# A change to a kernel

A Trainium2 kernel in raw Bass for eight cores. Each change is traced through the code before it is run; then its result is given, and at the end why.

## The inputs

From the reference program:

~~~python
D_MODEL = 2048
BATCH = 4
SEQ = 2048
DEPTH = 1
DEC_BATCH = 32
DEC_SEQ = 16
PAST_LEN = 4096
CHUNK = 64
Q_BLOCK = 128
EPS = 1e-6
MLA_HEADS = 8
Q_LORA = 512
KV_LORA = 512
NOPE_DIM = 128
ROPE_DIM = 64
V_DIM = 128
ROPE_THETA = 10000.0
MLA_SCALE = (NOPE_DIM + ROPE_DIM) ** -0.5
GLA_HEADS = 4
GLA_DK = 128
GLA_DV = 256
GATE_RANK = 16
GATE_TAU = 16.0
MLA_WIDTH = MLA_HEADS * V_DIM
GLA_WIDTH = GLA_HEADS * GLA_DV
MIX_WIDTH = MLA_WIDTH + GLA_WIDTH
IN_SPLITS = (Q_LORA, KV_LORA, ROPE_DIM, GLA_HEADS * GLA_DK, GLA_HEADS * GLA_DK, GLA_WIDTH, GATE_RANK, GLA_WIDTH)
D_IN = Q_LORA + KV_LORA + ROPE_DIM + 2 * GLA_HEADS * GLA_DK + GLA_WIDTH + GATE_RANK + GLA_WIDTH
D_FF = -(-8 * D_MODEL // (3 * 256)) * 256
PLE_DIM = 256
def setup_inputs(seed: int = 0) -> dict:
    key = jax.random.key(seed)
    ks = jax.random.split(key, 32)
    def nrm(k, shape, scale):
        return jax.random.normal(k, shape, jnp.float32) * scale
    def gain(k, n):
        return 1.0 + 0.05 * jax.random.normal(k, (DEPTH, n), jnp.float32)
    return {
        "x_prompt": nrm(ks[0], (BATCH, SEQ, D_MODEL), 1.0),
        "x_sample": nrm(ks[1], (DEC_BATCH, DEC_SEQ, D_MODEL), 1.0),
        "cache_ckv": nrm(ks[2], (DEPTH, DEC_BATCH, PAST_LEN, KV_LORA), 1.0),
        "cache_krope": nrm(ks[3], (DEPTH, DEC_BATCH, PAST_LEN, ROPE_DIM), 1.0),
        "state_gla": nrm(ks[4], (DEPTH, DEC_BATCH, GLA_HEADS, GLA_DK, GLA_DV), 2.0),
        "p_prompt": nrm(ks[5], (DEPTH, BATCH, SEQ, PLE_DIM), 1.0),
        "p_sample": nrm(ks[6], (DEPTH, DEC_BATCH, DEC_SEQ, PLE_DIM), 1.0),
        "g_pre_mix": gain(ks[7], D_MODEL),
        "w_in": nrm(ks[8], (DEPTH, D_MODEL, D_IN), D_MODEL ** -0.5),
        "g_q": gain(ks[9], Q_LORA),
        "w_uq": nrm(ks[10], (DEPTH, Q_LORA, MLA_HEADS * (NOPE_DIM + ROPE_DIM)), Q_LORA ** -0.5),
        "w_uk": nrm(ks[11], (DEPTH, KV_LORA, MLA_HEADS, NOPE_DIM), KV_LORA ** -0.5),
        "g_kv": gain(ks[12], KV_LORA),
        "w_ga": nrm(ks[13], (DEPTH, GATE_RANK, GLA_HEADS * GLA_DK), GATE_RANK ** -0.5),
        "b_ga": nrm(ks[14], (DEPTH, GLA_HEADS * GLA_DK), 0.1),
        "w_uv": nrm(ks[15], (DEPTH, KV_LORA, MLA_HEADS, V_DIM), KV_LORA ** -0.5),
        "g_gla": gain(ks[16], GLA_DV),
        "w_out": nrm(ks[17], (DEPTH, MIX_WIDTH, D_MODEL), MIX_WIDTH ** -0.5),
        "g_post_mix": gain(ks[18], D_MODEL),
        "g_pre_ffn": gain(ks[19], D_MODEL),
        "w_gate": nrm(ks[20], (DEPTH, D_MODEL, D_FF), D_MODEL ** -0.5),
        "w_up": nrm(ks[21], (DEPTH, D_MODEL, D_FF), D_MODEL ** -0.5),
        "w_down": nrm(ks[22], (DEPTH, D_FF, D_MODEL), D_FF ** -0.5),
        "g_post_ffn": gain(ks[23], D_MODEL),
        "w_ple": nrm(ks[24], (DEPTH, PLE_DIM, D_MODEL), PLE_DIM ** -0.5),
        "w_ple_gate": nrm(ks[25], (DEPTH, D_MODEL, D_MODEL), D_MODEL ** -0.5),
    }
~~~

## The kernel

This version passes the check below. Parts that the changes do not touch are left out, as marked.

~~~python
import numpy as np
import concourse.bass as bass
import concourse.mybir as mybir
from concourse.bass_utils import run_bass_kernel_spmd
from contextlib import ExitStack
F32 = mybir.dt.float32
BF16 = mybir.dt.bfloat16
AF = mybir.ActivationFunctionType
ALU = mybir.AluOpType
D = 2048
NOWN = 1088
NNAT = 2112
# ... lines 13 to 17 left out
LINE = 64
class Arena:
# ... lines 20 to 23 left out
    def at(self, off, shape, dt):
        es = 2 if dt == BF16 else 4
        n = int(np.prod(shape))
        nb = (n * es + LINE - 1) // LINE * LINE
        assert off % LINE == 0 and off + nb <= self.nbytes, (off, nb)
        ap = self.t[:, off // 4:(off + nb) // 4]
# ... lines 30 to 36 left out
        self.end = off + nb
# ... lines 38 to 44 left out
class ConstPack:
# ... lines 46 to 49 left out
    def add(self, name, arr):
# ... lines 51 to 54 left out
        self.cols.append(a)
        self.n += arr.shape[1]
    def pack(self):
        return np.ascontiguousarray(np.concatenate(self.cols, axis=1))
# ... lines 59 to 63 left out
def build_consts(p):
# ... lines 65 to 70 left out
    cb.add("ident", np.eye(128))
# ... lines 72 to 75 left out
    cb.add("ind3", np.concatenate([u >= 0, u < 64, u >= 64], axis=1) / 16)
# ... lines 77 to 85 left out
    ropek = np.concatenate([c, c, -s, s], axis=1).reshape(17, 128, 128).transpose(1, 0, 2).reshape(128, 17 * 128)
# ... lines 87 to 89 left out
    ropeq[0:64, 0:NOWN] = np.concatenate([c, c], axis=1).T
    ropeq[0:64, NOWN:] = np.concatenate([-s, s], axis=1).T
    return cf, cb, np.ascontiguousarray(ropek), ropeq
def build_program(cf_off, cf_n, cb_off, cb_n):
# ... lines 94 to 134 left out
    with ExitStack() as st:
        sem = lambda name: st.enter_context(nc.semaphore(name))
        sems = lambda name, n: [sem(f"{name}{i}") for i in range(n)]
        A = Arena(nc, st, 207 * 1024)
        bank_t = [st.enter_context(nc.psum_tensor(f"ps{i}", [128, 512], F32)) for i in range(8)]
        PS = [b[:, :] for b in bank_t]
        PSB = [b[:, :].bitcast(BF16) for b in bank_t]
# ... lines 142 to 146 left out
        D_RING = D_X + 95744
# ... lines 148 to 153 left out
        ckvT = A.alloc((4, NNAT), BF16)
        kgT = A.alloc((NNAT,), BF16)
# ... lines 156 to 165 left out
        ident = lambda T: cbv("ident", T, 0, T)
# ... lines 167 to 180 left out
        a_self, d_self = sem("act_step"), sem("dve_step")
# ... lines 182 to 188 left out
        def dve_step(inst):
            n_self["dve"] += 1
            inst.then_inc(d_self, 1)
            return n_self["dve"]
# ... lines 193 to 259 left out
        def keys_transposed(e, G):
# ... lines 261 to 264 left out
            for j in range(ns):
                i = e.transpose(out=PSB[7][0:80, j * 128:j * 128 + T], in_=kgb_r[G % 2][0:T, j, :], identity=ident(T))
# ... lines 267 to 326 left out
        def pa_act(e):
# ... lines 328 to 339 left out
            for G, (s0, ns, T) in enumerate(GRP):
# ... lines 341 to 347 left out
                if G < 4:
                    k = act_step(e.copy(out=lnv[:, 2 * G * 128:(2 * G + 2) * 128].rearrange("p (a t) -> p a t", t=128),
                               in_=rb.rearrange("p (a two t) -> p a two t", two=2, t=128)[:, :, 1, :]))
                else:
                    k = act_step(e.copy(out=lnv[:, 1024:1088], in_=rb))
                e.wait_ge(a_self, k)
                e.activation(out=rb, in_=rb, func=AF.Exp, scale=-0.5).then_inc(s_rb, 1)
# ... lines 355 to 364 left out
                e.activation(out=fnc[:, 0:w], in_=fnc[:, 0:w], func=AF.Exp, scale=-0.5).then_inc(s_fn, 1)
                for m in range(4):
                    e.wait_ge(s_cfd, 4 * G + m + 1)
                    e.copy(out=ckvT[:, m, s0 * 128:s0 * 128 + w], in_=cf_r[G % 2][m][:, 0:w]).then_inc(s_cb2, 1)
        def pa_dve(e):
            def gains(G, lo, hi):
                for s in range(GRP[G][0] + lo, GRP[G][0] + hi):
# ... lines 372 to 378 left out
            e.memset(kgT[64:96, :], 1.0).then_inc(s_init, 1)
# ... lines 380 to 382 left out
            for G, (s0, ns, T) in enumerate(GRP):
# ... lines 384 to 391 left out
                k = dve_step(e.tensor_copy(out=fnc[:, 0:w], in_=PS[5][:, 0:w]))
# ... lines 393 to 406 left out
                k = dve_step(e.tensor_copy(out=rcol[0:T, s0:s0 + ns], in_=PS[6][0:T, 400:400 + ns]))
# ... lines 408 to 413 left out
                for j in range(ns):
# ... lines 415 to 421 left out
                    k = dve_step(e.scalar_tensor_tensor(out=rts[0:T, j, 32:64], in0=P[:, 0:32], scalar=r, in1=tab[:, 96:128],
# ... lines 423 to 425 left out
                k = dve_step(e.tensor_tensor(out=krf[0:T, 0:ns, :], in0=rtc[0:T, 0:ns, :], in1=rts[0:T, 0:ns, :], op=ALU.add))
# ... lines 427 to 429 left out
                e.tensor_copy(out=kgT[0:80, s0 * 128:s0 * 128 + w], in_=PSB[7][0:80, 0:w]).then_inc(s_kgT, 1)
# ... lines 431 to 455 left out
        for s in range(17):
# ... lines 457 to 459 left out
            if own(s):
                PR.append(("q", s))
# ... lines 462 to 506 left out
        def g_pe(e):
# ... lines 508 to 514 left out
            def gate(s):
# ... lines 516 to 519 left out
                e.matmul(PS[3][0:T, :], lhsT=kgT[64:81, s * 128:s * 128 + T], rhs=WGA[64:81, :], start=True, stop=True,
# ... lines 521 to 542 left out
            def turn_qk(s):
# ... lines 544 to 548 left out
                for x, part in enumerate((kt_r[s % 2], qt)):
                    for h in range(4):
                        c = (x * 4 + h) * T
                        i = e.transpose(out=PSB[5][:, c:c + T], in_=part[0:T, h * 128:(h + 1) * 128], identity=ident(T))
# ... lines 553 to 594 left out
            def update(s, lo=0, hi=None):
# ... lines 596 to 598 left out
                for i_ in range(lo, n_up(s) if hi is None else hi):
                    ring_wait(e, ("u", s, i_))
                    for h in (2 * (i_ % 2), 2 * (i_ % 2) + 1):
                        l = kt_r[s % 2][0:T, h * 128:(h + 1) * 128] if s < 16 else khm[0:T, i_ // 2, h * 128:(h + 1) * 128]
                        i = e.matmul(pbank(("u", s, i_))[:, h % 2 * 256:(h % 2 + 1) * 256], lhsT=l,
# ... lines 604 to 661 left out
        def g_act(e):
            def gate(s):
# ... lines 664 to 669 left out
                k = act_step(e.activation(out=ab[0:T, :], in_=ab[0:T, :], func=AF.Exp, scale=-1.0))
                e.wait_ge(a_self, k)
                e.activation(out=ab[0:T, :], in_=ab[0:T, :], func=AF.Ln, bias=1.0).then_inc(s_ln, 1)
            def decay(s):
# ... lines 674 to 677 left out
                i = e.activation(out=E2[0:T, :], in_=d, func=AF.Exp, scale=1.0 if s % 2 == 0 and s < 16 else -1.0)
                if own(s):
                    if s > 1:
                        e.wait_ge(s_qt, n_own(s) - 1)
                    i = e.activation(out=E1[0:T, :], in_=d, func=AF.Exp)
                if s == 16:
                    i = e.activation(out=E3[0:T, :], in_=PS[6][0:T, :], func=AF.Exp)
# ... lines 685 to 690 left out
                e.activation(out=eb_r[s % 2][:, 0:12 if s < 16 else 16], in_=PS[3][:, 0:12 if s < 16 else 16],
                             func=AF.Exp).then_inc(s_eb, 1)
# ... lines 693 to 697 left out
            def turned(s):
# ... lines 699 to 702 left out
                e.copy(out=kq[:, 0:w], in_=PSB[5][:, 0:w]).then_inc(s_kq, 1)
# ... lines 704 to 719 left out
            def out_rms(s):
# ... lines 721 to 724 left out
                e.activation(out=rso[:, 0:w], in_=rso[:, 0:w], func=AF.Exp, scale=-0.5).then_inc(s_rso, 1)
# ... lines 726 to 755 left out
        def g_dve(e):
            def gate(s):
# ... lines 758 to 761 left out
                k = dve_step(e.scalar_tensor_tensor(out=la[0:T, :], in0=PS[3][0:T, :], scalar=0.0, in1=ab[0:T, :], op0=ALU.min,
                                                    op1=ALU.subtract))
                e.wait_ge(d_self, k)
                k = dve_step(e.tensor_copy(out=lah[0:T, :], in_=la[0:T, :]))
                e.wait_ge(d_self, k)
                e.tensor_tensor(out=lal[0:T, :], in0=la[0:T, :], in1=lah[0:T, :], op=ALU.subtract).then_inc(s_la, 1)
            def k_decay(s):
# ... lines 769 to 777 left out
                k = dve_step(e.tensor_scalar(out=rcm[0:T, :], in0=cfv("rowm_s", T), scalar1=rcol[0:T, s:s + 1], scalar2=None,
# ... lines 779 to 806 left out
            def state_add(s, lo=0, hi=None):
                e.wait_ge(s_eb, s + 1)
                for i_ in range(lo, n_up(s) if hi is None else hi):
                    key = ("u", s, i_)
                    e.wait_ge(s_p, p_at[key] + 1)
                    if i_ == 0 and s >= 1:
                        e.wait_ge(s_S, n_S(s - 1, 1))
                    if s < 16 and i_ == 0:
# ... lines 815 to 818 left out
                    if s == 16 and i_ % 2 == 0:
                        e.wait_ge(s_sm[i_ // 2], 16)
                    for h in (2 * (i_ % 2), 2 * (i_ % 2) + 1):
                        if s < 16:
                            S_f, c = Sst, 3 * h + (1 if own(s) else 0)
                        else:
                            S_f, c = Ssm[i_ // 2], 4 * h + i_ // 2
# ... lines 826 to 872 left out
        q_nopeT = A.at(wk_at, (8, NOWN), BF16)
        q_ropeT = A.at(wk_at + 17408, (8, NOWN), BF16)
# ... lines 875 to 916 left out
        def own_latents(e, lo, hi):
            for v in range(lo, hi):
# ... lines 919 to 934 left out
        def own_squares(e, lo, hi):
            for v in range(lo, hi):
# ... lines 937 to 939 left out
                if m == 0:
# ... lines 941 to 943 left out
                    e.activation(out=vv[:, 0:N], in_=lnv[:, t0:t0 + N], func=AF.Exp).then_inc(s_rsq, 1)
                e.activation(out=sqb[:, m, 0:N], in_=pbank(("c", v))[:, 0:N], func=AF.Square).then_inc(s_bf, 1)
        def own_rms(e, gi):
# ... lines 947 to 950 left out
            e.activation(out=fq[:, 0:N], in_=fq[:, 0:N], func=AF.Exp, scale=-0.5).then_inc(s_cqr, 1)
        def own_copies(e, lo, hi):
            for v in range(lo, hi):
# ... lines 954 to 1008 left out
        def q_act(e):
            e.wait_ge(s_rsq, 3)
            e.activation(out=rsq, in_=lnv, func=AF.Exp, scale=-0.5).then_inc(s_rsq, 1)
# ... lines 1012 to 1017 left out
            for n in range(24):
                t0, N = OG[n // 8]
                e.wait_ge(s_p, p_at[("n", n)] + 1)
                e.copy(out=q_nopeT[:, n % 8, t0:t0 + N], in_=pbank(("n", n))[:, 0:N]).then_inc(s_bf, 1)
        def q_dve(e):
            def r_scale(v):
                t0, N = OG[v % 3]
                e.wait_ge(s_p, p_at[("r", v)] + 1)
                if v >= 2:
                    e.wait_ge(s_silr, v - 1)
                e.tensor_tensor(out=tr_r[v % 2][:, 0:N], in0=pbank(("r", v))[:, 0:N], in1=rsq[:, t0:t0 + N],
                                op=ALU.mult).then_inc(s_tr2, 1)
            own_var(e, 2)
            own_normed(e, 2)
            e.wait_ge(s_rsq, 4)
            e.wait_ge(s_mx, 9)
            r_scale(0)
            for v in range(24):
                f, (t0, N) = v // 3, OG[v % 3]
                if v < 23:
                    r_scale(v + 1)
                e.wait_ge(s_silr, v + 1)
                m = mixT[:, 8 + f, t0:t0 + N]
                e.scalar_tensor_tensor(out=m, in0=sgb_r[v % 2][:, 0:N], scalar=GV[:, 36 + f % 2:37 + f % 2], in1=m,
                                       op0=ALU.mult, op1=ALU.mult).then_inc(s_rg, 1)
            e.wait_ge(s_rope, 32)
            e.wait_ge(s_cqn, 3)
            for n in range(24):
                gi, h = n // 8, n % 8
                t0, N = OG[gi]
                e.wait_ge(s_px, n + 1)
                px, pxr = PS[4 + n % 2 * 2][0:64, 0:N], PS[5 + n % 2 * 2][0:64, 0:N]
                ta, tb = ta_r[n % 2]
                if n >= 2:
                    e.wait_ge(s_qr, n - 1)
                dve_step(e.tensor_tensor(out=ta[0:64, 0:N], in0=px, in1=ROPQ[0:64, 0, t0:t0 + N], op=ALU.mult))
                k = dve_step(e.tensor_tensor(out=tb[0:64, 0:N], in0=pxr, in1=ROPQ[0:64, 1, t0:t0 + N], op=ALU.mult))
                e.wait_ge(d_self, k)
                e.tensor_tensor(out=q_ropeT[0:64, h, t0:t0 + N], in0=ta[0:64, 0:N], in1=tb[0:64, 0:N],
                                op=ALU.add).then_inc(s_qr, 1)
        q_end = wk_at + 34816
        A.top = XT0
        WUK = A.alloc((4, 1024), BF16)
        WUV = A.alloc((4, 1024), BF16)
        K_r = A.ring(2, (2048,), BF16)
        V_r = A.ring(2, (16, 128), BF16)
        ctok_r = A.ring(4, (4, 512), BF16)
        ct_at = A.top
        cT_r = A.ring(3, (4, 512), BF16)
        WUKT = A.at(ct_at, (8, 512), BF16)
        assert A.top <= D_RING - 1024
        krT_r = [A.at(D_RING - 1024, (512,), BF16), A.at(q_end, (512,), BF16)]
        A.top = D_RING + 14 * 4096
        krT_r.append(A.alloc((512,), BF16))
        P_r = A.ring(4, (512,), BF16)
        rl = A.alloc((512,), F32)
        q_s = A.alloc((4, 4, 128), BF16)
        q_m = A.alloc((4, 128), BF16)
        ckvn = A.alloc((512,), BF16)
        Ps_r = A.ring(2, (512,), BF16)
        Pn = A.alloc((4, 64), BF16)
        pTs_r = A.ring(2, (512,), BF16)
        acc = A.alloc((512,), F32)
# ... lines 1081 to 1086 stand in the diff
        is_masked = lambda a, s: s % 2 == 1 and s // 2 >= 4 * (a % 2)
        n_masked = lambda t: sum(1 for x in SETS[:t + 1] if is_masked(*x))
        q_cols = lambda a, s: slice(a % 2 * 512 + lo_of(a, s), a % 2 * 512 + 512)
        def expand_after(a, s):
            return s // 2 if a % 2 == 1 and s % 2 == 1 and a < 15 else None
        def step_after(a, s):
            x = 5 * (a // 2)
            x += 0 if a % 2 == 0 and s == 7 else (1 + s // 4 if a % 2 == 1 and s % 4 == 3 else 100)
            return x if x < 39 else None
        NG = 36
        W_SLOT = [0, 10, 11, 12, 13, 1, 2, 3, 6, 7, 8, 4, 5, 9, 14, 15]
# ... lines 1098 to 1108 stand in the diff
            if x is not None:
                if 0 <= x - 1 < NG:
                    ring_use.append(("S", x - 1))
                if 0 <= x - 2 < NG:
                    tr_use.append(("PT", x - 2))
                if x >= 11 and (x - 11) % 9 == 0:
                    tr_use.append(("OT", (x - 11) // 9))
        v_at = {k: v for v, k in enumerate(ring_use)}
        u_at = {k: u for u, k in enumerate(tr_use)}
        s_wuk, s_wuv, s_wukt = sem("wuk_loaded"), sem("wuv_loaded"), sem("wukT_loaded")
        s_qlat, s_qs, s_qm = sem("qlat_done"), sem("qlat_ready"), sem("q_new_ready")
        s_ex, s_exK, s_exV = sem("expanded"), sem("K_ready"), sem("V_ready")
        s_sc, s_exp, s_msk, s_pv, s_fin = sem("scores_done"), sem("exp_ready"), sem("masked"), sem("pv_done"), sem("mla_mixed")
        s_ct, s_T, s_tA, s_tD = sems("cache_loaded", 4), sem("transposed"), sem("trans_copied_act"), sem("trans_copied_dve")
        s_cT = sems("cacheT_loaded", 3)
        s_ssc, s_nb, s_sP, s_al = sem("smp_scores_done"), sem("smp_max_ready"), sem("smp_exp_ready"), sem("smp_alpha_ready")
# ... lines 1125 to 1133 stand in the diff
                e.wait_ge(s_sP, k[1] + 1)
            elif k[2] < 4:
                e.wait_ge(s_exK, 4 * k[1] + k[2] + 1)
            else:
                e.wait_ge(s_exV, 4 * k[1] + k[2] - 3)
        def trans_ready(e, u):
            e.wait_ge(s_tA if u % 2 == 0 else s_tD, u // 2 + 1)
        def c_pool(e):
            e.wait_ge(s_rg, 24)
            e.wait_ge(s_gst, 80)
            e.dma_start(out=WUKT, in_=w_ukT.rearrange("p (h c) -> p h c", c=512)).then_inc(s_wukt, 16)
            e.dma_start(out=WUK, in_=w_uk.rearrange("(k p) n -> p k n", p=128)).then_inc(s_wuk, 16)
            e.dma_start(out=WUV, in_=w_uv.rearrange("(k p) n -> p k n", p=128)).then_inc(s_wuv, 16)
            for c in range(32):
                if c == 0:
                    e.wait_ge(s_qlat, 4)
                if c >= 3:
                    e.wait_ge(s_ssc, g_of(c - 3) + 1)
                e.dma_start(out=cT_r[c % 3], in_=c_ft[c].rearrange("p (k t) -> p k t", k=4)).then_inc(s_cT[c % 3], 16)
                e.dma_start(out=krT_r[c % 3][0:64, :], in_=c_rt[c]).then_inc(s_cT[c % 3], 16)
                if c >= 4:
                    e.wait_ge(s_pvs, g_of(c - 4) + 1)
                e.dma_start(out=ctok_r[c % 4], in_=c_tok[c].rearrange("p (r n) -> p r n", r=4)).then_inc(s_ct[c % 4], 16)
            for d in range(11):
                if d == 5:
                    e.wait_ge(s_pv, SETS.index((13, 15)) + 1)
                e.dma_start(out=A.at(D_RING + W_SLOT[d] * 4096, (16, 128), BF16),
                            in_=w_out_t[d].rearrange("p (k c) -> p k c", c=128)).then_inc(s_wl[W_SLOT[d]], 16)
        def c_pe(e):
# ... lines 1163 to 1169 stand in the diff
                                     start=c == 0, stop=c == 3, skip_group_check=True)
                        continue
                    for j in range(4):
                        b = (k - 4) * 4 + j
                        i = e.matmul(ps[:, j * 128:(j + 1) * 128], lhsT=ckvT[:, c, b * 128:(b + 1) * 128],
                                     rhs=WUV[:, c, h * 128:(h + 1) * 128], start=c == 0 and j == 0, stop=c == 3,
                                     skip_group_check=True)
                i.then_inc(s_ex, 1)
            def scores(t):
                a, s = SETS[t]
                v, h, lo = v_at[("sc", t)], a // 2, lo_of(a, s)
# ... lines 1181 to 1189 stand in the diff
                h, lo, last = a // 2, lo_of(a, s), s == 8 * (a % 2) + 7
                if is_masked(a, s):
                    e.wait_ge(s_msk, n_masked(t))
                else:
                    e.wait_ge(s_exp, t + 1)
                if s == 0:
                    e.wait_ge(s_exV, 4 * (h + 1))
                    if a:
                        e.wait_ge(s_fin, a)
                p = P_r[t % 4][:, lo:512]
                e.matmul(PS[3][:, lo:512], lhsT=V_r[h % 2][:, s, :], rhs=p, start=s == 0, stop=last, skip_group_check=True)
# ... lines 1201 to 1210 stand in the diff
                if 0 <= g < NG:
                    e.wait_ge(s_sP, g + 1)
                    if g % 9 == 0:
                        trans(("PT", g), [(64, 0)], [Pn[:, g // 9, :]])
                    else:
                        trans(("PT", g), [(128, kb * 128) for kb in range(4)],
                              [Ps_r[g % 2][:, kb * 128:(kb + 1) * 128] for kb in range(4)])
                s_ = (x - 11) // 9 if x >= 11 and (x - 11) % 9 == 0 else None
                if s_ is not None:
                    e.wait_ge(s_son, s_ + 1)
                    trans(("OT", s_), [(128, c * 128) for c in range(4)], [onb_s[:, c * 128:(c + 1) * 128] for c in range(4)])
                g = x - 1
                if 0 <= g < NG:
                    v, q = v_at[("S", g)], g // 9
                    ring_free(e, v)
# ... lines 1226 to 1242 stand in the diff
                    trans_ready(e, u_at[("PT", g)])
                    if g:
                        e.wait_ge(s_acc, g)
                    if g >= 10 and (g - 10) % 9 == 0:
                        e.wait_ge(s_uvA, (g - 10) // 9 + 1)
                    if g % 9 == 0:
                        e.matmul(PS[7], lhsT=pTs_r[g % 2][0:64, 0:128], rhs=ckvn[0:64, :], start=True, stop=True,
                                 skip_group_check=True).then_inc(s_pvs, 1)
                    else:
                        c = chunk_of(g)
                        e.wait_ge(s_ct[c % 4], 16 * (c // 4 + 1))
                        for kb in range(4):
                            i = e.matmul(PS[7], lhsT=pTs_r[g % 2][:, kb * 128:(kb + 1) * 128],
                                         rhs=ctok_r[c % 4][:, kb, :], start=kb == 0, stop=kb == 3,
                                         skip_group_check=True)
                        i.then_inc(s_pvs, 1)
                if s_ is not None:
                    trans_ready(e, u_at[("OT", s_)])
                    if x - 2 < NG:
                        e.wait_ge(s_acc, x - 1)
                    for h in range(8):
                        for c in range(4):
                            i = e.matmul(PS[7][:, h * 16:(h + 1) * 16], lhsT=WUV[:, c, h * 128:(h + 1) * 128],
                                         rhs=oT[:, c, h * 16:(h + 1) * 16], start=h == 0 and c == 0, stop=h == 7 and c == 3,
                                         skip_group_check=True)
                    i.then_inc(s_uv, 1)
            e.wait_ge(s_bf, 36)
            e.wait_ge(s_qr, 24)
            e.wait_ge(s_wukt, 16)
            for c in range(4):
                for h in range(8):
                    i = e.matmul(PS[3 + c][:, h * 64:(h + 1) * 64], lhsT=WUKT[:, h, c * 128:(c + 1) * 128],
                                 rhs=q_nopeT[:, h, 1024:1088], start=h == 0, stop=h == 7, skip_group_check=True)
                i.then_inc(s_qlat, 1)
            for c in range(4):
                i = e.transpose(out=PSB[2][0:64, c * 128:(c + 1) * 128], in_=ckvT[:, c, 2048:2112], identity=ident(128))
            i.then_inc(s_qlat, 1)
            e.wait_ge(s_wuk, 16)
            e.wait_ge(s_wuv, 16)
# ... lines 1282 to 1293 stand in the diff
                if step_after(a, s) is not None:
# ... lines 1295 to 1301 stand in the diff
                return pTs_r[k[1] % 2][0:64, 0:128], bank[0:64, 0:128]
            return pTs_r[k[1] % 2], bank[:, 0:512]
        def trans_of_step(x):
            us = [u_at[("PT", x - 2)]] if 0 <= x - 2 < NG else []
            return us + ([u_at[("OT", (x - 11) // 9)]] if x >= 11 and (x - 11) % 9 == 0 else [])
        def c_act(e):
            def exp_set(t):
                a, s = SETS[t]
                lo, v = lo_of(a, s), v_at[("sc", t)]
# ... lines 1311 to 1321 stand in the diff
                        e.wait_ge(s_T, u + 1)
                        o, i = trans_out(u)
# ... lines 1324 to 1330 stand in the diff
                        e.activation(out=Pn[:, q, q * 16:q * 16 + 16], in_=ps[:, 0:16], func=AF.Exp, scale=MLA_SCALE, bias=nb,
                                     accum_out=rsc[:, g:g + 1]).then_inc(s_sP, 1)
                    else:
                        e.activation(out=Ps_r[g % 2], in_=ps, func=AF.Exp, scale=MLA_SCALE, bias=nb,
                                     accum_out=rsc[:, g:g + 1]).then_inc(s_sP, 1)
                        e.activation(out=alc[:, g:g + 1], in_=nbc[:, g - 1:g], func=AF.Exp, scale=-1.0,
                                     bias=nb).then_inc(s_al, 1)
                if x >= 11 and (x - 11) % 9 == 0:
                    s_ = (x - 11) // 9
                    e.wait_ge(s_uv, s_ + 1)
                    e.copy(out=mixT[:, 0:8, 1024 + 16 * s_:1040 + 16 * s_],
                           in_=PS[7][:, 0:128].rearrange("p (a b) -> p a b", b=16)).then_inc(s_uvA, 1)
            for c in range(4):
                e.wait_ge(s_qlat, c + 1)
                e.copy(out=q_s[:, c].rearrange("p s (h t) -> p s h t", t=16),
                       in_=PS[3 + c].rearrange("p (h s t) -> p s h t", s=4, t=16)).then_inc(s_qs, 1)
# ... lines 1347 to 1357 stand in the diff
                if step_after(a, s) is not None:
                    sample_step(step_after(a, s))
            e.wait_ge(s_pv, NS)
            e.copy(out=junk[:, 0:1], in_=GV[:, 0:1]).then_inc(stage_end["act"], 1)
        def c_dve(e):
            def mask_set(t):
                a, s = SETS[t]
                if is_masked(a, s):
                    p = P_r[t % 4][:, lo_of(a, s):lo_of(a, s) + 128]
                    e.wait_ge(s_exp, t + 1)
                    e.tensor_tensor(out=p, in0=p, in1=cbv("matt"),
                                    op=ALU.mult).then_inc(s_msk, 1)
# ... lines 1370 to 1376 stand in the diff
                e.wait_ge(d_self, k)
                e.tensor_tensor(out=mixT[:, a // 2, a % 2 * 512:a % 2 * 512 + 512], in0=PS[3], in1=rl,
                                op=ALU.mult).then_inc(s_fin, 1)
            def sample_step(x):
                for u in trans_of_step(x):
                    if u % 2 == 1:
                        e.wait_ge(s_T, u + 1)
                        o, i = trans_out(u)
                        e.tensor_copy(out=o, in_=i).then_inc(s_tD, 1)
                g = x - 1
# ... lines 1387 to 1393 stand in the diff
                                        op0=ALU.mult).then_inc(s_nb, 1)
                    else:
                        e.wait_ge(s_nb, g)
                        e.tensor_scalar(out=nbc[:, g:g + 1], in0=mxc[:, g:g + 1], scalar1=-MLA_SCALE,
                                        scalar2=nbc[:, g - 1:g], op0=ALU.mult, op1=ALU.min).then_inc(s_nb, 1)
                g = x - 2
                if not 0 <= g < NG:
                    return
                e.wait_ge(s_pvs, g + 1)
                if g % 9 == 0:
                    k = dve_step(e.tensor_copy(out=lc[:, g:g + 1], in_=rsc[:, g:g + 1]))
                    e.tensor_copy(out=acc, in_=PS[7]).then_inc(s_acc, 1)
                    return
                e.wait_ge(s_al, n_alpha(g))
                e.wait_ge(s_acc, g)
                k = dve_step(e.tensor_scalar(out=lc[:, g:g + 1], in0=lc[:, g - 1:g], scalar1=alc[:, g:g + 1],
                                             scalar2=rsc[:, g:g + 1], op0=ALU.mult, op1=ALU.add))
                e.scalar_tensor_tensor(out=acc, in0=acc, scalar=alc[:, g:g + 1], in1=PS[7], op0=ALU.mult,
                                       op1=ALU.add).then_inc(s_acc, 1)
                if g % 9 == 8:
                    e.wait_ge(d_self, k)
                    k = dve_step(e.reciprocal(out=lc[:, g:g + 1], in_=lc[:, g:g + 1]))
                    e.wait_ge(d_self, k)
                    e.wait_ge(s_acc, g + 1)
                    e.tensor_scalar(out=onb_s, in0=acc, scalar1=lc[:, g:g + 1], scalar2=None, op0=ALU.mult).then_inc(s_son, 1)
            e.wait_ge(s_bf, 36)
            e.wait_ge(s_qr, 24)
            e.memset(Pn, 0.0).then_inc(s_qm, 1)
            e.tensor_copy(out=q_m[0:64].rearrange("p s (h t) -> p s h t", t=16),
                          in_=q_ropeT[0:64, 0:8, 1024:1088].rearrange("p h (s t) -> p s h t", t=16)).then_inc(s_qm, 1)
            e.wait_ge(s_qlat, 5)
# ... lines 1425 to 1435 stand in the diff
                if k is not None and k >= 4:
                    v_copy(a // 2 + 1, k)
                if step_after(a, s) is not None:
                    sample_step(step_after(a, s))
            e.wait_ge(s_fin, 16)
            e.memset(rl[:, 0:1], 0.0).then_inc(stage_end["dve"], 1)
        RING = D_RING
        XT = D_X
        slot = lambda s: A.at(RING + s * 4096, (16, 128), BF16)
        fT = mixT
        actA = A.at(XT, (44, 512), BF16)
        actB = A.at(XT + 45056, (44, 576), BF16)
        xr_r = [A.at(XT + o, (576,), F32) for o in (7168, 9472, 11776, 23296)]
        sq_r = [A.at(XT + 14080 + i * 1152, (576,), BF16) for i in range(4)]
        sqh_r = [A.at(XT + 18688 + i * 1152, (576,), BF16) for i in range(4)]
        hA = A.at(XT + 26112, (16, 512), F32)
        hB = A.at(XT + 58880, (16, 576), F32)
        foA = A.at(mix_at, (16, 512), F32)
        foB = A.at(RING + 7 * 4096, (16, 576), F32)
        rs = A.at(RING + 65536, (1088,), F32)
        sg_r = [A.at(RING + 65536 + 4352 + i * 2048, (512,), F32) for i in range(2)]
        sq2_r = [A.at(RING + 65536 + 4352 + i * 1024, (512,), BF16) for i in range(4)]
        h2A = A.at(XT, (16, 512), BF16)
        hr_r = [A.at(RING + 65536 + 8448 + i * 2304, (576,), F32) for i in range(2)]
        hr_r += [A.at(XT + 16384 + i * 2304, (576,), F32) for i in range(3)]
        wpl = A.at(XT + 23296, (2, 2048), BF16)
        pT = A.at(XT + 31488, (2, NOWN), BF16)
        h2B = A.at(XT + 45056, (16, 576), BF16)
        pg_x = [A.at(XT + 35840 + i * 4096, (16, 128), BF16) for i in range(2)]
        pg_x += [A.at(XT + 63488 + i * 4096, (16, 128), BF16) for i in range(7)]
        COL = {"A": slice(0, 512), "B": slice(512, 1024), "R": slice(1024, 1088)}
        WID = {"A": 512, "B": 512, "R": 64}
        SUMB = {"A": 5, "B": 6, "R": 7}
        abr = lambda lo, hi: [(d, c) for d in range(lo, hi) for c in "ABR"]
        skew = lambda lo, hi: [(d, "A") for d in range(lo, hi)] + [(d, c) for d in range(lo, hi) for c in "BR"]
        WS, FS, PG0 = 0, 7, 10
        WSEQ = abr(0, WS) + skew(WS, 16)
        FSEQ = skew(0, FS) + abr(FS, 44)
        DSEQ = abr(0, 14) + skew(14, 16)
        GSEQ = skew(0, PG0) + abr(PG0, 16)
        non_r = lambda seq, ix: sum(1 for _, c in seq[:ix + 1] if c != "R")
        t_wo, t_gu = lambda d: d, lambda m, x: 16 + 2 * m + x
        t_dn, t_pg = lambda d, q: 104 + 3 * d + q, lambda d: 152 + d
        KQ = [16, 16, 12]
        place = [W_SLOT[t % 16] for t in range(104)] + [t % 7 for t in range(48)]
        before = [max([u for u in range(t) if place[u] == place[t]], default=-1) for t in range(152)]
        nth = [w_loads_before(place[t]) + sum(1 for u in range(t + 1) if place[u] == place[t]) for t in range(152)]
        pg_slot = {d: (6 if d == 2 else d - 3) for d in range(2, 9)}
        pg_occ = {d: (t_dn(13, 2) if d == 2 else t_dn(14, 0) + d - 3) for d in range(2, 9)}
        pg_own = {0: 0, 1: 1, **{d: d - 7 for d in range(9, 16)}}
        pgw = lambda d: slot(pg_slot[d]) if d in pg_slot else pg_x[pg_own[d]]
        last_A = lambda seq: max(ix for ix, (d, c) in enumerate(seq) if c == "A")
        s_plw = sem("ple_loaded")
        n_loads = lambda p: w_loads_before(p) + sum(1 for t in range(152) if place[t] == p)
        s_wd, s_om, s_ev, s_sum = sem("d_w_done"), sem("out_done"), sem("out_copied"), sem("sum_done")
        s_rs, s_h, s_hsq, s_hsum, s_f = sem("rstd_ready"), sem("h_ready"), sem("h_squared"), sem("h_sum_done"), sem("f_ready")
        s_xr, s_hst = sems("res_loaded", 5), sem("h_stored")
        s_ff, s_silu, s_gu = sem("ff_done"), sem("silu_ready"), sem("gated_ready")
        s_om2, s_ev2, s_sum2, s_h2, s_h2b = (sem("down_done"), sem("down_copied"), sem("sum2_done"), sem("h2_ready"),
                                             sem("h2_bf16"))
        s_g, s_sig, s_gz, s_y, s_ys = sem("pg_done"), sem("sig_ready"), sem("pg_free"), sem("y_ready"), sem("y_stored")
        hview = lambda n: hA[:, n, :] if n < 16 else hB[:, n - 16, :]
# ... lines 1498 to 1557 left out
        def d_pe(e):
            def sums_at(seq, ix):
                lo = max([x for x in range(ix) if seq[x][1] != "R"], default=0)
                return range(lo, ix)
# ... lines 1562 to 1577 left out
            e.wait_ge(s_exp, NS)
# ... lines 1579 to 1601 left out
            for ix, (m, c) in enumerate(FSEQ):
# ... lines 1603 to 1609 left out
                for x, ps in ((0, g), (1, u)):
# ... lines 1611 to 1613 left out
                    for k in range(16):
                        i = e.matmul(ps, lhsT=slot(place[t])[:, k, :], rhs=fT[:, k, COL[c]], start=k == 0 and (x == 0 or c != "R"),
# ... lines 1616 to 1665 left out
        def d_act(e):
            def rstd(parts, lo, hi):
                for bank, c0, w in parts:
                    k = act_step(e.activation(out=rs[:, c0:c0 + w], in_=PS[bank][:, 0:w], func=AF.Ln, scale=1.0 / D, bias=EPS))
                e.wait_ge(a_self, k)
                e.activation(out=rs[:, lo:hi], in_=rs[:, lo:hi], func=AF.Exp, scale=-0.5).then_inc(s_rs, 1)
# ... lines 1672 to 1681 left out
            def evac(seq, ix, view, om, w_done, ring, done, copied):
# ... lines 1683 to 1687 left out
                ps = PS[ix % 5][:, 0:WID[c]]
                e.copy(out=outA(view, d, c), in_=ps)
                if ix >= len(ring):
                    e.wait_ge(done, ix - len(ring) + 1)
                e.activation(out=ring[ix % len(ring)][:, 0:WID[c]], in_=ps, func=AF.Square).then_inc(copied, 1)
# ... lines 1693 to 1725 left out
            def h2_cast(n):
                e.wait_ge(s_h2, n + 1)
                e.copy(out=h2view(n), in_=foview(n)).then_inc(s_h2b, 1)
# ... lines 1729 to 1751 left out
        def d_dve(e):
            def scaled(n, view, g0, r):
                e.wait_ge(s_rs, r)
                return dve_step(e.scalar_tensor_tensor(out=view(n), in0=view(n), scalar=GV[:, g0 + n % 16:g0 + n % 16 + 1],
# ... lines 1756 to 1762 left out
            def h_tiles(lo, hi, r):
                k = scaled(lo, hview, 38, r)
                for n in range(lo, hi):
# ... lines 1766 to 1768 left out
            def h2_tiles(lo, hi, r):
                k = scaled(lo, foview, 54, r)
                for n in range(lo, hi):
# ... lines 1772 to 1774 left out
            def f_tiles(lo, r):
                e.wait_ge(s_rs, r)
                for n in range(lo, lo + 16):
# ... lines 1778 to 1854 left out
def _prep_inputs(inp):
# ... lines 1856 to 1864 left out
    gvec = np.concatenate([g("g_pre_mix").reshape(16, 128).T, g("g_pre_ffn").reshape(16, 128).T,
                           g("g_q").reshape(4, 128).T, g("g_gla").reshape(2, 128).T,
                           g("g_post_mix").reshape(16, 128).T, g("g_post_ffn").reshape(16, 128).T,
                           g("g_kv").reshape(4, 128).T], axis=1)
# ... lines 1869 to 1871 left out
    w_rot = np.concatenate([w_uq[:, :, 160:192], w_uq[:, :, 128:160]], axis=2).reshape(512, 512)
    tiles = lambda w, k, n: f32(w.reshape(k, 128, n, 128).transpose(2, 1, 0, 3).reshape(n, 128, k * 128))
    w_gu = np.stack([tiles(g("w_gate"), 16, 44), tiles(g("w_up"), 16, 44)], axis=1).reshape(88, 128, 2048)
    shared = {
# ... lines 1876 to 1879 left out
        "w_kg_t": rows(np.concatenate([w_in[:, 1024:1088], w_in[:, 3136:3152]], axis=1)),
        "w_uq_t": rows(np.concatenate([w_uq.reshape(512, 1536), w_rot], axis=1)),
        "w_ukT": f32(g("w_uk").transpose(2, 1, 0).reshape(128, 4096)),
        "w_uk": f32(g("w_uk").reshape(512, 1024)), "w_uv": f32(g("w_uv").reshape(512, 1024)),
        "w_ga": f32(np.concatenate([g("w_ga"), g("b_ga")[None, :]], axis=0)),
# ... lines 1885 to 1888 left out
    for c in range(8):
# ... lines 1890 to 1897 left out
        m["x_ownT"] = f32(np.concatenate([blocks[own].reshape(1024, D), xs_c], axis=0).T)
        m["p_ownT"] = f32(np.concatenate([pp[b].reshape(16, 128, 256)[own].reshape(1024, 256),
                                          psm[4 * c:4 * c + 4].reshape(64, 256)], axis=0).T)
# ... lines 1901 to 1909 left out
        maps.append(m)
# ... lines 1911 to 1918 left out
def kernel(**inp):
# ... lines 1920 to 1922 left out
    R = res.results
# ... lines 1924 to 1949 left out
~~~

## The check

Each version is built for the chip and then run in the instruction-level simulator with its race detector on. The run must end, and the outputs must be finite and agree with the reference within bounds. A version can fail by a data race, a semaphore race, a deadlock, NaN or inf, wrong values, a read of memory that it has not written, or a refusal by the build. The simulator fills memory that was never written with NaN and refuses most reads of bytes that still belong to an earlier tile.

## Change 1, to the kernel above

~~~diff
--- before.py
+++ after.py
@@ -1081,6 +1081,7 @@
         onb_s = A.alloc((512,), BF16)
         oT = A.alloc((4, 128), BF16)
         mxc, nbc, alc, rsc, lc = (A.alloc((40,), F32) for _ in range(5))
+        SC = [PS[b] for b in (0, 1, 2, 6)]
         SETS = [(a, s) for a in range(16) for s in range(8 * (a % 2) + 8)]
         NS = len(SETS)
         lo_of = lambda a, s: max(0, s // 2 - 4 * (a % 2)) * 128
@@ -1098,11 +1099,11 @@
         chunk_of = lambda g: 8 * (g // 9) + g % 9 - 1
         g_of = lambda c: 9 * (c // 8) + c % 8 + 1
         n_alpha = lambda g: g - g // 9
-        ring_use = [("ex", 0, k) for k in range(8)] + [("sc", 0), ("sc", 1)]
+        ring_use = [("ex", 0, k) for k in range(8)] + [("sc", 0), ("sc", 1), ("sc", 2)]
         tr_use = []
         for t, (a, s) in enumerate(SETS):
-            if t + 2 < NS:
-                ring_use.append(("sc", t + 2))
+            if t + 3 < NS:
+                ring_use.append(("sc", t + 3))
             if expand_after(a, s) is not None:
                 ring_use.append(("ex", a // 2 + 1, expand_after(a, s)))
             x = step_after(a, s)
@@ -1125,9 +1126,9 @@
         s_pvs, s_acc, s_son, s_uv, s_uvA = (sem("smp_pv_done"), sem("smp_acc_ready"), sem("smp_on_ready"), sem("smp_uv_done"),
                                            sem("smp_mixed"))
         def ring_free(e, v):
-            if v < 3:
+            if v < 4:
                 return
-            k = ring_use[v - 3]
+            k = ring_use[v - 4]
             if k[0] == "sc":
                 e.wait_ge(s_exp, k[1] + 1)
             elif k[0] == "S":
@@ -1163,7 +1164,7 @@
             def expand(h, k):
                 v = v_at[("ex", h, k)]
                 ring_free(e, v)
-                ps = PS[v % 3]
+                ps = SC[v % 4]
                 for c in range(4):
                     if k < 4:
                         i = e.matmul(ps, lhsT=WUK[:, c, h * 128:(h + 1) * 128], rhs=ckvT[:, c, k * 512:(k + 1) * 512],
@@ -1181,9 +1182,9 @@
                 ring_free(e, v)
                 e.wait_ge(s_exK, 4 * (h + 1))
                 ks = slice(s * 128, (s + 1) * 128)
-                e.matmul(PS[v % 3][:, lo:512], lhsT=K_r[h % 2][:, ks], rhs=q_nopeT[:, h, q_cols(a, s)], start=True, stop=False,
+                e.matmul(SC[v % 4][:, lo:512], lhsT=K_r[h % 2][:, ks], rhs=q_nopeT[:, h, q_cols(a, s)], start=True, stop=False,
                          skip_group_check=True)
-                e.matmul(PS[v % 3][:, lo:512], lhsT=kgT[0:64, ks], rhs=q_ropeT[0:64, h, q_cols(a, s)], start=False,
+                e.matmul(SC[v % 4][:, lo:512], lhsT=kgT[0:64, ks], rhs=q_ropeT[0:64, h, q_cols(a, s)], start=False,
                          stop=True, skip_group_check=True).then_inc(s_sc, 1)
             def pv(t):
                 a, s = SETS[t]
@@ -1201,10 +1202,10 @@
                 e.matmul(PS[4][:, lo:512], lhsT=cbv("ones0") if s == 0 else ones, rhs=p, start=s == 0, stop=last, skip_group_check=True).then_inc(s_pv, 1)
             def trans(key, outs, ins):
                 u = u_at[key]
-                if u >= 2:
-                    trans_ready(e, u - 2)
+                if u >= 1:
+                    trans_ready(e, u - 1)
                 for o, i_ in zip(outs, ins):
-                    i = e.transpose(out=PSB[5 + u % 2][0:o[0], o[1]:o[1] + 128], in_=i_, identity=ident(128))
+                    i = e.transpose(out=PSB[5][0:o[0], o[1]:o[1] + 128], in_=i_, identity=ident(128))
                 i.then_inc(s_T, 1)
             def sample_step(x):
                 g = x - 2
@@ -1226,17 +1227,17 @@
                     if g % 9 == 0:
                         new = slice(2048 + 16 * q, 2064 + 16 * q)
                         for c in range(4):
-                            e.matmul(PS[v % 3][:, 0:16], lhsT=q_s[:, c, q, :], rhs=ckvT[:, c, new], start=c == 0, stop=False,
+                            e.matmul(SC[v % 4][:, 0:16], lhsT=q_s[:, c, q, :], rhs=ckvT[:, c, new], start=c == 0, stop=False,
                                      skip_group_check=True)
-                        e.matmul(PS[v % 3][:, 0:16], lhsT=q_m[0:64, q, :], rhs=kgT[0:64, new], start=False, stop=True,
+                        e.matmul(SC[v % 4][:, 0:16], lhsT=q_m[0:64, q, :], rhs=kgT[0:64, new], start=False, stop=True,
                                  skip_group_check=True).then_inc(s_ssc, 1)
                     else:
                         c = chunk_of(g)
                         e.wait_ge(s_cT[c % 3], 32 * (c // 3 + 1))
                         for k in range(4):
-                            e.matmul(PS[v % 3], lhsT=q_s[:, k, q, :], rhs=cT_r[c % 3][:, k, :], start=k == 0, stop=False,
+                            e.matmul(SC[v % 4], lhsT=q_s[:, k, q, :], rhs=cT_r[c % 3][:, k, :], start=k == 0, stop=False,
                                      skip_group_check=True)
-                        e.matmul(PS[v % 3], lhsT=q_m[0:64, q, :], rhs=krT_r[c % 3][0:64, :], start=False, stop=True,
+                        e.matmul(SC[v % 4], lhsT=q_m[0:64, q, :], rhs=krT_r[c % 3][0:64, :], start=False, stop=True,
                                  skip_group_check=True).then_inc(s_ssc, 1)
                 g = x - 2
                 if 0 <= g < NG:
@@ -1282,12 +1283,12 @@
             e.wait_ge(s_qm, 3)
             for k in range(8):
                 expand(0, k)
-            scores(0)
-            scores(1)
+            for t in range(3):
+                scores(t)
             e.wait_ge(s_qs, 4)
             for t, (a, s) in enumerate(SETS):
-                if t + 2 < NS:
-                    scores(t + 2)
+                if t + 3 < NS:
+                    scores(t + 3)
                 pv(t)
                 if expand_after(a, s) is not None:
                     expand(a // 2 + 1, expand_after(a, s))
@@ -1295,7 +1296,7 @@
                     sample_step(step_after(a, s))
         def trans_out(u):
             k = tr_use[u]
-            bank = PSB[5 + u % 2]
+            bank = PSB[5]
             if k[0] == "OT":
                 return oT, bank[:, 0:512].rearrange("p (a b) -> p a b", b=128)
             if k[1] % 9 == 0:
@@ -1311,11 +1312,11 @@
                 e.wait_ge(s_sc, t + 1)
                 if t >= 4:
                     e.wait_ge(s_pv, t - 3)
-                e.activation(out=P_r[t % 4][:, lo:512], in_=PS[v % 3][:, lo:512], func=AF.Exp,
+                e.activation(out=P_r[t % 4][:, lo:512], in_=SC[v % 4][:, lo:512], func=AF.Exp,
                              scale=MLA_SCALE).then_inc(s_exp, 1)
             def k_copy(h, k):
                 e.wait_ge(s_ex, 8 * h + k + 1)
-                e.copy(out=K_r[h % 2][:, k * 512:(k + 1) * 512], in_=PS[v_at[("ex", h, k)] % 3]).then_inc(s_exK, 1)
+                e.copy(out=K_r[h % 2][:, k * 512:(k + 1) * 512], in_=SC[v_at[("ex", h, k)] % 4]).then_inc(s_exK, 1)
             def sample_step(x):
                 for u in trans_of_step(x):
                     if u % 2 == 0:
@@ -1324,7 +1325,7 @@
                         e.copy(out=o, in_=i).then_inc(s_tA, 1)
                 g = x - 1
                 if 0 <= g < NG:
-                    ps, nb = PS[v_at[("S", g)] % 3], nbc[:, g:g + 1]
+                    ps, nb = SC[v_at[("S", g)] % 4], nbc[:, g:g + 1]
                     e.wait_ge(s_nb, g + 1)
                     if g % 9 == 0:
                         q = g // 9
@@ -1347,11 +1348,11 @@
             e.wait_ge(s_qm, 2)
             for k in range(4):
                 k_copy(0, k)
-            exp_set(0)
-            exp_set(1)
+            for t in range(3):
+                exp_set(t)
             for t, (a, s) in enumerate(SETS):
-                if t + 2 < NS:
-                    exp_set(t + 2)
+                if t + 3 < NS:
+                    exp_set(t + 3)
                 k = expand_after(a, s)
                 if k is not None and k < 4:
                     k_copy(a // 2 + 1, k)
@@ -1370,7 +1371,7 @@
             def v_copy(h, k):
                 e.wait_ge(s_ex, 8 * h + k + 1)
                 e.tensor_copy(out=V_r[h % 2][:, (k - 4) * 4:(k - 3) * 4, :],
-                              in_=PS[v_at[("ex", h, k)] % 3].rearrange("p (a b) -> p a b", b=128)).then_inc(s_exV, 1)
+                              in_=SC[v_at[("ex", h, k)] % 4].rearrange("p (a b) -> p a b", b=128)).then_inc(s_exV, 1)
             def finish(a, t):
                 e.wait_ge(s_pv, t + 1)
                 k = dve_step(e.reciprocal(out=rl, in_=PS[4]))
@@ -1387,7 +1388,7 @@
                 if 0 <= g < NG:
                     w = 16 if g % 9 == 0 else 512
                     e.wait_ge(s_ssc, g + 1)
-                    k = dve_step(e.reduce_max(out=mxc[:, g:g + 1], in_=PS[v_at[("S", g)] % 3][:, 0:w], axis=mybir.AxisListType.X))
+                    k = dve_step(e.reduce_max(out=mxc[:, g:g + 1], in_=SC[v_at[("S", g)] % 4][:, 0:w], axis=mybir.AxisListType.X))
                     e.wait_ge(d_self, k)
                     if g % 9 == 0:
                         e.tensor_scalar(out=nbc[:, g:g + 1], in0=mxc[:, g:g + 1], scalar1=-MLA_SCALE, scalar2=None,
@@ -1425,11 +1426,11 @@
             e.tensor_copy(out=ckvn[0:64, :], in_=PSB[2][0:64, 0:512]).then_inc(s_qm, 1)
             for k in range(4, 8):
                 v_copy(0, k)
-            mask_set(0)
-            mask_set(1)
+            for t in range(3):
+                mask_set(t)
             for t, (a, s) in enumerate(SETS):
-                if t + 2 < NS:
-                    mask_set(t + 2)
+                if t + 3 < NS:
+                    mask_set(t + 3)
                 if s == 8 * (a % 2) + 7:
                     finish(a, t)
                 k = expand_after(a, s)
~~~

### Trace

**Step 1. The hunks in order.**
- 1081: adds `SC`, four f32 banks in the order 0, 1, 2, 6.
- 1098: `ring_use` is seeded with `("sc", 2)`, and the lookahead goes from `t + 2` to `t + 3`.
- 1125: `ring_free` looks back four entries and returns without a wait for `v < 4`.
- 1163, 1181: the matmul outputs of `expand` and `scores` move to `SC[v % 4]`.
- 1201: `trans` uses bank 5 only and waits for transpose `u - 1`.
- 1226: the sample scores move to `SC[v % 4]`.
- 1282: the PE prologue issues three scores, then keeps a lead of three.
- 1295: `trans_out` reads bank 5 only.
- 1311, 1324: ACT reads `SC[v % 4]` in `exp_set`, `k_copy` and the sample exp.
- 1347: the ACT prologue and loop get a lead of three.
- 1370, 1387, 1425: DVE reads `SC[v % 4]`, and its masks get a lead of three.

**Step 2. Do the slot sequences agree between engines?** The order in `ring_use` is ex 0..7 at v = 0..7, then sc 0, 1, 2 at v = 8, 9, 10. At t = 0 comes sc 3, v = 11. PE runs eight `expand(0, k)`, three scores, then `scores(t + 3)`, `pv(t)`, the expand and the step. That is the list's order. Each consumer indexes through `v_at`, so the bank is the same on both sides: sc 3 is written and read in `SC[3]`, and ex k = 5 (v = 5) in `SC[1]`. At the end, `t + 3 < NS` stops all three engines alike; the last trip that issues a score is t = NS − 4. The numbering is consistent.

**Step 3. Does the four-slot wait protect steady state?** At v = 11, `k = ring_use[7] = ("ex", 0, 7)`, so PE waits for `s_exV >= 4*0 + 7 - 3 = 4`, which is the copy out of the old occupant of `SC[3]`. At v = 8 it waits on ring entry 4, that is `s_exV >= 1`, bank 0. At v = 4 it waits on entry 0, `s_exK >= 1`. An "S" entry waits for `s_sP`, whose ACT exp follows `s_nb`, and `s_nb` follows DVE's maximum. Both readers are therefore covered. From the second occupant of each slot onwards, the order holds.

**Step 4. Does the lead of three deadlock or overrun `P_r`?** `exp_set(t)` for t >= 4 waits `s_pv >= t - 3`. On trip t it runs set t + 3 and needs t pv's, that is through pv(t − 1), which PE issued on the previous trip. `P_r` has four slots and the overwritten one is that of set t − 1, so it is free. On the first trip, sets 0 to 2 fill slots 0 to 2 and set 3 fills slot 3.

PE's `scores(t + 3)` needs the entry four back. With no extras that is sc(t − 1). When the previous trip added an expand and a step (a odd, s = 3), the four before sc(t + 3) are S, ex, sc(t + 2) and what precedes it, at newest sc(t + 1) or an older extra. ACT reaches exp(t + 1) on trip t − 2, needing only pv(t − 3). No cycle appears there.

At a set change, `pv` with s == 0 waits `s_fin >= a`. DVE's `finish(a, t')` stands after `mask_set(t' + 3)`. That mask needs the exp of set t' + 3, whose score PE issues before pv(t'). The chain closes with no loop.

**Step 5. K and V rings under the longer lead.** At s = 13 of an odd a, scores of the next head start and wait `s_exK >= 4 * (h + 1)`. The K expands finish at s = 7 of that same odd a (k = 0..3), so PE issued them several trips earlier. V's k = 7 comes at s = 15, before the next head's `pv`, which waits `s_exV`. `K_r[(h + 1) % 2]` held head h − 1, whose scores precede the expand on the PE queue; matmuls complete in program order, as the Trainium skill's TensorE page states, so `s_ex` implies they are done.

**Step 6. One transpose bank.** Transpose u waits `trans_ready(e, u - 1)`: u = 1 waits `s_tA >= 1`, u = 2 waits `s_tD >= 1`, u = 3 waits `s_tA >= 2`. Each is the reader of the previous occupant of bank 5. At x = 11, PT(9) and OT(0) share the step: PE writes PT, then waits `s_son` and PT's copy, then writes OT. `s_son` for the first sample comes from DVE's step x = 10, already behind it, and neither copier waits on OT before copying PT. The first transpose into bank 5 comes after `e.wait_ge(s_qs, 4)`, so the query copy out of bank 5 is finished by then. Bank 5 is sound.

**Step 7. Bank 6 at its first use.** `("ex", 0, 3)` has v = 3, so its output is `SC[3] = PS[6]`, and `ring_free` returns at `if v < 4`. Who used bank 6 last? Before the expands PE runs `e.matmul(PS[3 + c][:, h * 64:(h + 1) * 64], ...)` for c = 0..3, so c = 3 writes all 512 columns of bank 6 and raises `s_qlat` to 4. ACT then waits `e.wait_ge(s_qlat, c + 1)` and runs `e.copy(out=q_s[:, c]..., in_=PS[3 + c]...)`, reading bank 6 at c = 3 and raising `s_qs` to 4.

What does PE wait for between those matmuls and `expand(0, 3)`? The lines are contiguous: the four transposes into `PSB[2]`, `s_wuk >= 16`, `s_wuv >= 16`, `s_qm >= 3`, then `expand(0, 0..2)` with no ring wait, then `expand(0, 3)`. The wait `e.wait_ge(s_qs, 4)` stands only after all eight expands and three scores.

**Step 8. Could any of those waits imply ACT's copy indirectly?** `s_wuk` and `s_wuv` come from Pool's loads, which wait on `s_rg` and `s_gst`, both of earlier work. `s_qm` is raised three times by DVE: the memset of `Pn`, the `q_m` copy, and the `ckvn` copy after `e.wait_ge(s_qlat, 5)`. DVE waits on PE there and not on `s_qs` or anything ACT does after `s_qlat`. ACT has no increment in the chain.

In the old code, v = 3 had bank 0 and waited `s_exK >= 1`, raised by ACT after its four query copies, and no expand touched bank 6. With four slots the first ACT-dependent wait is at v = 4, after bank 6 has been written.

So PE's `matmul(PS[6], ..., start=c == 0)` and ACT's read of `PS[3 + 3]` touch the same bank, partitions and bytes with no order between them. The PSUM page says that a TensorE write beside a ScalarE read of one bank × quadrant raises a collision and can spoil the read.

**Step 9. Remaining places.** The earlier rotary reads of bank 6 in `q_dve` are closed by `s_qr >= 24`. Bank 2's transposed latents are closed by `s_qm >= 3` before v = 2. Later use of bank 6 in the last stage is mostly in left-out lines. Operands stay f32 PSUM on PE, ACT and DVE, all legal, and no buffer grows.

**Step 10. Weighing.** The steady-state ring, the lead of three and the single transpose bank hold. The unordered pair on bank 6 in the prologue exists on every schedule and comes before any attention set. If the copy happened to finish first, values would be right, but the order is still missing, and the check's race detector should report it. The forecast is a data race between `expand(0, 3)` and ACT's fourth query copy.

Verdict before the run: it fails with a data race (chance of passing: 4 in 100).

### Result

The version failed with a data race.

~~~text
PsumBankConflict: PSUM bank conflict (core 0): PE WRITE(ps6) and the earlier Activation READ(ps6) both use PSUM bank 6, partitions 0-31, and nothing orders them: the earlier instruction is Activation instruction #394 and engine PE is only synchronized with Activation instructions through #390.
Prior Instruction I-16698 : ACT TensorCopy out=[dt.bfloat16@arena_set+99360:[[105984, 128], [1, 512]]] in=[dt.float32@ps6_set:[[512, 128], [16, 4], [64, 8], [1, 16]]]  update:S[qlat_ready]++1
Current Instruction I-4264 :  PE Matmult out=[dt.float32@ps6_set:[[512, 128], [1, 512]]] in=[dt.bfloat16@arena_set+20448:[[105984, 128], [1, 512]], dt.bfloat16@arena_set+34208:[[105984, 128], [1, 128]]] start_tensor_calc=True stop_tensor_calc=False tile_size=(128, 128) tile_position=(0, 0) 
~~~

## Trying a fix

Steps 7 and 8 found this fault. Activation instruction #394 reads `ps6` in the fourth query copy; PE's `expand(0, 3)`, at v = 3, overwrites it while synchronized only through #390. PE must receive `s_qs >= 4`, printed as `qlat_ready`, before the expands.

~~~diff
--- before.py
+++ after.py
@@ -1282,9 +1282,9 @@
             e.wait_ge(s_wuv, 16)
             e.wait_ge(s_qm, 3)
+            e.wait_ge(s_qs, 4)
             for k in range(8):
                 expand(0, k)
             for t in range(3):
                 scores(t)
-            e.wait_ge(s_qs, 4)
             for t, (a, s) in enumerate(SETS):
                 if t + 3 < NS:
~~~

The moved wait puts all four query copies before any expand, so bank 6 is read out before `expand(0, 3)` writes it. ACT's copies need only `s_qlat`, which PE has already raised, so no wait loop arises. Bank 5 keeps the same wait before its first transpose. No count or space changes. The remaining risk is a fault that the first one hid, in the longer lead or in left-out lines of the last stage; the printed waits cover both, so a pass is likely. Chance of passing: 90 in 100.

The patched version passed the check.

The pass confirms that the moved wait closes the conflict and uncovers no further fault in the simulator; the patched version was not run on a chip. It cures the fault and keeps the whole change. `expand(0, 0)` to `expand(0, 2)` give up their overlap with the query copies; the wait just before `expand(0, 3)` would do. The forecast's "the printed waits cover both" guessed at left-out last-stage lines.

## Why change 1 failed

The rule is that accesses by two engines to one PSUM bank and quadrant must be ordered, here PE's first ring write to bank 6 after ACT's last read of it; the check's race detector enforces it. In the kernel before the change v = 3 used bank 0 and waited `s_exK >= 1`, and bank 6 was next written after `s_qs >= 4`. On a chip the overlap depends on timing (not run), but the Trainium skill's PSUM page says such a collision raises an error and spoils data.

The trace in hindsight. The forecast was right, by the right cause. Step 7 decided it, with step 8 ruling out an indirect order through `s_qm` or the weight loads. Step 4's "That mask needs the exp of set t' + 3" is false: set t' + 3 has s = 2, `is_masked` asks for an odd s, and so `mask_set(t' + 3)` waits for nothing. The absence of a loop there stands. Step 9's "Operands stay f32 PSUM" holds for the score ring but not for the transposes, since they write bank 5 through the bf16 view `PSB[5]`. The recounts agree: v = 11 waits `s_exV >= 4`, `exp_set(t + 3)` needs `s_pv >= t`, OT(0) falls at x = 11. Step 9 left the last stage's use of bank 6 to left-out lines, and step 8 took `s_gst` as earlier work though its increments are not printed. The patched version's pass settles in the simulator that the four-bank ring, the longer lead, the single transpose bank and the last stage's use of bank 6 run clean; the failing version shows nothing past the first conflict.

To carry over. When a PSUM ring gains a bank, find the last accesses to that bank by every other engine before the ring starts and the waits that order the ring's first use, which the look-back does not guard, after them; the ring's own look-back covers only later occupants.
